# A change to a kernel

A Trainium2 kernel in Tile. Each change is traced through the code before it is run; then its result is given, and at the end why.

## The inputs

From the reference program:

~~~python
D_MODEL = 1024
BATCH = 1
SEQ = 2048
DEPTH = 1
HEAD_DIM = 64
N_Q_HEADS = 8
N_KV_HEADS = 2
Q_PER_KV = N_Q_HEADS // N_KV_HEADS
ATTN_WIDTH = N_Q_HEADS * HEAD_DIM
KV_WIDTH = N_KV_HEADS * HEAD_DIM
WINDOW = 128
ATTN_BLOCK = 128
ROPE_THETA = 10000.0
SSM_HEADS = 8
SSM_HEAD_DIM = 64
SSM_WIDTH = SSM_HEADS * SSM_HEAD_DIM
SSM_GROUPS = 2
HEADS_PER_GROUP = SSM_HEADS // SSM_GROUPS
D_STATE = 128
CONV_WIDTH = 4
CHUNK = 128
CONV_CH = SSM_WIDTH + 2 * SSM_GROUPS * D_STATE
MIX_WIDTH = ATTN_WIDTH + SSM_WIDTH
IN_PROJ = ATTN_WIDTH + 2 * KV_WIDTH + SSM_WIDTH + CONV_CH + SSM_HEADS
D_FF = -(-8 * D_MODEL // (3 * 256)) * 256
N_MOD = 6
EPS = 1e-6
kernel_name = "hymba_swa_sink_ssd_adaln_layer"
~~~

The reference program's inputs, by name, type and shape:

~~~text
x: float32 [1, 2048, 1024]
c: float32 [1, 1024]
positions: int32 [1, 2048]
w_ada: float32 [1, 1024, 6144]
b_ada: float32 [1, 6144]
norm1_w: float32 [1, 1024]
w_in: float32 [1, 1024, 2312]
conv_w: float32 [1, 4, 1024]
conv_b: float32 [1, 1024]
dt_bias: float32 [1, 8]
a_log: float32 [1, 8]
d_skip: float32 [1, 8]
attn_sinks: float32 [1, 8]
ssm_norm_w: float32 [1, 512]
w_out: float32 [1, 1024, 1024]
norm2_w: float32 [1, 1024]
w_gate_up: float32 [1, 1024, 5632]
w_down: float32 [1, 2816, 1024]
final_norm_w: float32 [1024]
~~~

## The kernel

This version passes the check below. Parts that the changes do not touch are left out, as marked.

~~~python
import math
from contextlib import ExitStack, nullcontext
from itertools import chain
import numpy as np
import concourse.bass as bass
import concourse.tile as tile
from concourse import mybir
from concourse.masks import make_identity
from concourse._compat import with_exitstack
F32 = mybir.dt.float32
F32R = mybir.dt.float32r
I32 = mybir.dt.int32
AF = mybir.ActivationFunctionType
ALU = mybir.AluOpType
P = 128
S = 2048
D = 1024
KT = D // P
T = 512
NB = S // T
NT = T // P
FF = 2816
NF = FF // P
KP = NF // 2
CHUNKS = ((0, 4), (4, 8), (8, 11))
EPS = 1e-6
NEG = -1e30
RAW, SPLIT = 5, 6
TMP, M1, M2, M4 = 8, 3, 8, 4
MIX, MIX2, MIX1, RATIO_UP = 0.78, 1.1, 1.25, 0.75
URGENT = 1000
HALF = 32
ROPE_THETA = 10000.0
# ... lines 34 to 36 left out
PI_IN = float(np.nextafter(np.float32(math.pi), np.float32(0)))
ROUND = 1.5 * 2.0 ** 23
@with_exitstack
def hymba_layer(ctx, tc, xT, xtok, pos, wada, wadk, vecs, rows, wq, wkv, wz, wx, wo, wgu, wd, outT):
    nc = tc.nc
    cst = ctx.enter_context(tc.tile_pool(name="cst", bufs=1))
    wt = ctx.enter_context(tc.tile_pool(name="wt", bufs=1))
    fw = ctx.enter_context(tc.tile_pool(name="fw", bufs=1))
    mixing, projecting, widening = ExitStack(), ExitStack(), ExitStack()
    sb = mixing.enter_context(tc.tile_pool(name="mix", bufs=1, side="right"))
    xp = widening.enter_context(tc.tile_pool(name="mxp", bufs=1))
    ip = projecting.enter_context(tc.tile_pool(name="inp", bufs=1, side="right"))
    pp = ctx.enter_context(tc.tile_pool(name="pp", bufs=1, space=bass.MemoryType.PSUM))
    dr = ctx.enter_context(tc.tile_pool(name="dr", bufs=1, space=bass.MemoryType.DRAM))
    def big(tag, bufs, dt=F32, pool=sb):
        return pool.tile([P, T], dt, name=tag, tag=tag, bufs=bufs)
    def pair(tag, bufs, dt=F32R, pool=sb):
        two = pool.tile([P, 2, T], dt, name=tag, tag=tag, bufs=bufs)
        return two[:, 0, :], two[:, 1, :]
    def bank(tag, bufs):
        return pp.tile([P, T], F32, name=tag, tag=tag, bufs=bufs)
    def dense():
        return bank("d", 4)
    def side_bank(i):
        return bank(("am", "at", "sm", "st")[i], 1)
    def tmp():
        return big("t", TMP, pool=fw)
    def sums(pool=fw):
        return big("acc", 1, pool=pool)
    class tiles:
        def __init__(self, pool, n1, n2, n4):
            self.pool, self.n1, self.n2, self.n4 = pool, n1, n2, n4
        def m1(self):
            return small([P, 2 * P], "m1", self.n1, pool=self.pool)
        def m2(self):
            return big("m2", self.n2, pool=self.pool)
        def m4(self):
            return self.pool.tile([P, 2, T], F32R, name="m4", tag="m4", bufs=self.n4)
    common, extra = tiles(sb, M1, M2, M4), tiles(xp, 3, 9, 4)
    def norm_bank():
        return dense()
    def small(shape, name, bufs=2, dt=F32, pool=sb):
        return pool.tile(shape, dt, name=name, tag=name, bufs=bufs)
    def const(shape, name, dt=F32, pool=sb):
        return pool.tile(shape, dt, name=name, tag=name, bufs=1)
# ... lines 82 to 87 left out
    conv_w = vec[:, 72:104].rearrange("p (c i) -> p c i", i=4)
# ... lines 89 to 109 left out
    for before in (amask[:, 0:P], amask[:, 2 * P:3 * P]):
# ... lines 111 to 117 left out
    def silu_rows():
        for i in range(2):
            dg, bk = tmp(), side_bank(i)
            for j in range(4):
                nc.vector.tensor_scalar(dg[:, j * P:(j + 1) * P], ident, ccol[:, 4 * i + j:4 * i + j + 1], 0.0,
                                        ALU.mult, ALU.add)
            nc.tensor.matmul(bk, ones, dg, start=True, stop=True)
            nc.scalar.copy(csil[:, i * T:(i + 1) * T], bk)
    def silu_columns():
        th = tmp()[:, 0:KT]
        nc.scalar.activation(th, ccol, AF.Tanh, scale=0.5)
        nc.vector.scalar_tensor_tensor(ccol, th, 1.0, ccol, ALU.add, ALU.mult)
    mod = const([P, 48], "mod", pool=cst)
    def ada(i, m):
        w = m().rearrange("p h t -> p (h t)").bitcast(F32)
        nc.sync.dma_start(w, wada[i])
        nc.vector.tensor_tensor_reduce(w, w, csil, 0.5, b_ada[:, i:i + 1], ALU.mult, ALU.add, mod[:, i:i + 1])
    def ada_loads(batch, ws):
        for w, src in zip(ws, wadk[batch]):
            nc.sync.dma_start(w.rearrange("p h t -> p (h t)"), src)
        return ws
    def ada_products(ws, out, ks):
        for k in ks:
            nc.tensor.matmul(out[0:1, :], ccol[:, k:k + 1], ws[k // 2][:, k % 2, :], start=k == 0, stop=k == KT - 1)
    def ada_columns(out, turned, d):
        line = tmp()[0:1, :]
        nc.scalar.copy(line, out[0:1, :])
        for j in range(4):
            nc.tensor.matmul(turned[:, 2 * j:2 * j + 2], line[:, j * P:(j + 1) * P], ones[0:1, 0:2], start=True, stop=True)
        got = turned[:, 0:8].rearrange("p (j k) -> p j k", k=2)[:, :, 0]
        for at, src in ((8 + d, got[:, 0:2]), (d, got[:, 2:4])):
            nc.vector.scalar_tensor_tensor(mod[:, at:at + 2], src, 0.5, b_ada[:, at:at + 2], ALU.mult, ALU.add)
        nc.vector.scalar_tensor_tensor(scl1[:, d:d + 2], mod[:, 8 + d:10 + d], 1.0, n1w[:, d:d + 2], ALU.add, ALU.mult)
    held_back = set()
    def urgent():
        return tc.high_priority(URGENT)
    def behind(engine):
        traced = nc.cur_bb.bb.instructions
        return tc.issue_after(next(i for i in reversed(traced) if i.engine == engine and i.name not in held_back))
# ... lines 157 to 162 left out
        for _ in range(2):
# ... lines 164 to 178 left out
        def work():
            return common.m2()[:, 0:n]
# ... lines 181 to 196 left out
    def rope_tables(angles):
        for dst, r in angles:
            nc.scalar.activation(dst, r, AF.Sin)
    def rsqrt(y, ms, n, eng=nc.vector, tag="rsq", pool=cst):
        scr = small([P, 3, n], tag, 1, pool=pool)
        a, b, xh = (scr[:, i, :] for i in range(3))
        nc.vector.tensor_scalar(a.bitcast(I32), ms.bitcast(I32), 1, None, ALU.logical_shift_right)
        nc.vector.tensor_scalar(y.bitcast(I32), a.bitcast(I32), -1.0, float(0x5F3759DF), ALU.mult, ALU.add)
        if eng is nc.gpsimd:
            eng.tensor_scalar(xh, ms, -0.5, 0.0, ALU.mult, ALU.add)
            for _ in range(3):
                eng.tensor_tensor(a, y, y, ALU.mult)
                eng.tensor_tensor(b, a, xh, ALU.mult)
                eng.tensor_scalar(a, b, 1.0, 1.5, ALU.mult, ALU.add)
                eng.tensor_tensor(y, a, y, ALU.mult)
            return
        for _ in range(3):
            nc.vector.tensor_tensor(a, y, y, ALU.mult)
            nc.vector.scalar_tensor_tensor(b, a, -0.5, ms, ALU.mult, ALU.mult)
            nc.vector.scalar_tensor_tensor(y, b, 1.5, y, ALU.add, ALU.mult)
    split_d = {}
    def weight(src, n, key, store, fresh=False):
        two = wt.tile([P, 2, 528], F32R, name="w", tag="w", bufs=SPLIT)
# ... lines 220 to 223 left out
        raw = wt.tile([P, 528], F32, name="raw", tag="raw", bufs=RAW)
# ... lines 225 to 227 left out
        if store:
            split_d[key] = dr.tile([P, 2, n], F32, name="w_" + "_".join(str(k) for k in key))
            nc.sync.dma_start(split_d[key], two[:, :, :n].bitcast(F32))
        return hi, lo
    def mm3(out, ahi, alo, bhi, blo, first, last):
        nc.tensor.matmul(out, ahi, bhi, start=first, stop=False)
        nc.tensor.matmul(out, ahi, blo, start=False, stop=False)
        mm3.last = nc.tensor.matmul(out, alo, bhi, start=False, stop=last)
    def square_into(acc, x, first, eng=nc.gpsimd, tmp=tmp):
        if first:
            nc.scalar.activation(acc, x, AF.Square)
        else:
            sq = tmp()[:, 0:x.shape[1]]
            nc.scalar.activation(sq, x, AF.Square)
            eng.tensor_tensor(acc, acc, sq, ALU.add)
    def rstd(acc, eng=nc.vector, st=None):
        st, n = norm_bank() if st is None else st, acc.shape[1] // P
        for t in range(n):
            nc.tensor.matmul(st[:, 2 * t:2 * t + 2], acc[:, t * P:(t + 1) * P], ones[:, 0:2], start=True, stop=True)
        return root_of(st, n, eng)
    def root_of(st, n, eng=nc.vector):
        ms = small([P, NT], "ms", 1, pool=cst)[:, 0:n]
        return root_of_sum(ms, n, eng, st[:, 0:2 * n].rearrange("p (t k) -> p t k", k=2)[:, :, 0])
    def root_of_sum(ms, n, eng=nc.vector, total=None):
        nc.vector.tensor_scalar(ms, ms if total is None else total, 1.0 / D, EPS, ALU.mult, ALU.add)
        y = small([P, NT], "rstd", 5, pool=cst)[:, 0:n]
        rsqrt(y, ms, n, eng)
        return y
    def quick_root(st, n, pool):
        scr = small([P, 4, NT], "qr", 2, pool=pool)
        ms, root, y, a = (scr[:, i, 0:n] for i in range(4))
        nc.vector.tensor_scalar(ms, st[:, 0:2 * n].rearrange("p (t k) -> p t k", k=2)[:, :, 0], 1.0 / D, EPS,
                                ALU.mult, ALU.add)
        nc.scalar.activation(root, ms, AF.Sqrt)
        nc.vector.reciprocal(y, root)
        nc.vector.tensor_tensor(a, y, y, ALU.mult)
        nc.vector.scalar_tensor_tensor(a, a, -0.5, ms, ALU.mult, ALU.mult)
        nc.vector.scalar_tensor_tensor(y, a, 1.5, y, ALU.add, ALU.mult)
        return y
    def diagonal(y):
        n = y.shape[1]
        dg = tmp()[:, 0:n * P]
        for t in range(n):
            nc.vector.tensor_scalar(dg[:, t * P:(t + 1) * P], ident, y[:, t:t + 1], 0.0, ALU.mult, ALU.add)
        return dg
    def spread(y, bc=None, dg=None):
        dg = diagonal(y) if dg is None else dg
        bc = (norm_bank() if bc is None else bc)[:, 0:dg.shape[1]]
        nc.tensor.matmul(bc, ones, dg, start=True, stop=True)
        return bc
    def modulated(x, bc, scale, shift, into):
        nc.vector.scalar_tensor_tensor(x, x, scale, bc, ALU.mult, ALU.mult)
        hi, lo = into
        nc.scalar.activation(hi, x, AF.Identity, bias=shift)
        nc.vector.scalar_tensor_tensor(lo, x, shift, hi.bitcast(F32), ALU.add, ALU.subtract)
        return hi, lo
    def load_x(b, d):
        x = tmp()
        load_x.last = nc.sync.dma_start(x, xT[b, d])
        return x
    def halved(two):
        return two[:, 0, :], two[:, 1, :]
    taken = [0]
    def operand():
        group = taken[0] // 4 % 3
        taken[0] += 1
        return pair(f"hl{group}", 4, pool=xp if group == 2 else ip)
# ... lines 295 to 302 left out
        ms = small([P, NT], "ms", 1, pool=cst)
# ... lines 304 to 315 left out
    q_d = [dr.tile([P, T], F32, name=f"q{t}") for t in range(S // P)]
    z_d = [dr.tile([P, T], F32, name=f"z{t}") for t in range(S // P)]
    kv_d = [dr.tile([P, 2 * P], F32, name=f"kv{t}") for t in range(S // P)]
    xs_d = [dr.tile([8, P, T], F32, name=f"xs{b}") for b in range(NB)]
    dt_of = {}
    def staged():
        return small([P, 256], "so", 6, pool=ip)
    def rope(dst, src, heads, gt, eng=nc.gpsimd):
        s4 = src.rearrange("p (h two j) -> p h two j", two=2, j=HALF)
        d4 = dst.rearrange("p (h two j) -> p h two j", two=2, j=HALF)
        tm = big("s", 3, pool=fw)[:, :heads * 64]
        t4 = tm.rearrange("p (h two j) -> p h two j", two=2, j=HALF)
        c = cos[:, gt, :].unsqueeze(1).broadcast_to([P, heads, HALF])
        s = sin[:, gt, :].unsqueeze(1).broadcast_to([P, heads, HALF])
        for i in range(2):
            nc.vector.tensor_tensor(d4[:, :, i, :], s4[:, :, i, :], c, ALU.mult)
            nc.vector.tensor_tensor(t4[:, :, i, :], s4[:, :, 1 - i, :], s, ALU.mult)
        for i, op in ((0, ALU.subtract), (1, ALU.add)):
            eng.tensor_tensor(d4[:, :, i, :], d4[:, :, i, :], t4[:, :, i, :], op)
# ... lines 335 to 349 left out
    def queries(b, h):
        yield from two_parts(b, h, "q", wq, lambda part, t, ps: query(b, part, t, ps))
    def query(b, part, t, ps):
        q = staged()
        rope(q, ps, 4, b * NT + t)
        nc.sync.dma_start(q_d[b * NT + t][:, part * 256:part * 256 + 256], q)
# ... lines 356 to 377 left out
    def first_columns(h):
# ... lines 379 to 393 left out
            key_value(0, t, ps, nc.vector)
        for t, ps in enumerate(qb):
            q = extra.m2()
            rope(q, ps, 8, t, nc.vector)
            nc.sync.dma_start(q_d[t], q)
    def key_value(b, t, ps, eng=nc.gpsimd):
        kv = staged()
        rope(kv[:, 0:P], ps[:, 0:P], 2, b * NT + t, eng)
        nc.scalar.copy(kv[:, P:2 * P], ps[:, P:2 * P])
        nc.vector.tensor_tensor(dt_of[b][:, t, :], ps[:, 2 * P:2 * P + 8], dt_bias, ALU.add)
        nc.sync.dma_start(kv_d[b * NT + t], kv)
    def keys_values(b, h, halves=(0, 1), bank_of=lambda i: dense()):
        if b and 0 in halves:
            dt_of[b] = small([P, NT, 8], "dt", 3)
        for half in halves:
            for t, ps in (yield from tokens(b, h, "kv", wkv, 264, (2 * half, 2 * half + 1), bank_of)):
                with urgent():
                    key_value(b, t, ps)
            yield
    def convolved(b, h):
        ending = []
        def end(c, cv, th, o):
            with behind(mybir.EngineType.Activation):
                nc.scalar.activation(th, cv, AF.Tanh)
            with behind(mybir.EngineType.DVE):
                nc.vector.scalar_tensor_tensor(o, th, 1.0, cv, ALU.add, ALU.mult)
            nc.sync.dma_start(xs_d[b][c], o)
        def evicted(c, ps):
            cin = small([P, T + 3], "cin", 2, pool=ip)
            nc.gpsimd.tensor_copy(cin[:, 0:3], halo[:, c, :])
            nc.scalar.copy(cin[:, 3:T + 3], ps)
            nc.gpsimd.tensor_copy(halo[:, c, :], cin[:, T:T + 3])
            cv, th, o = big("s", 3, pool=fw), big("s", 3, pool=fw), big("sx", 2, pool=ip)
            nc.scalar.activation(cv, cin[:, 0:T], AF.Identity, scale=conv_w[:, c, 0:1], bias=conv_b[:, c:c + 1])
            nc.vector.scalar_tensor_tensor(cv, ps, conv_w[:, c, 3:4], cv, ALU.mult, ALU.add)
            nc.scalar.activation(th, cin[:, 1:1 + T], AF.Copy, scale=conv_w[:, c, 1:2])
            nc.vector.scalar_tensor_tensor(th, cin[:, 2:2 + T], conv_w[:, c, 2:3], th, ALU.mult, ALU.add)
            nc.gpsimd.tensor_tensor(cv, cv, th, ALU.add)
            return c, cv, th, o
        for c in range(8):
            ps = dense()
            for half in range(2):
                if half:
                    if ending:
                        end(*ending.pop())
                    yield
                whi, wlo = weight(wx[c, half], T, ("x", c, half), b == 1)
                for i in range(4):
                    k = 4 * half + i
                    ws = slice(i * P, (i + 1) * P)
                    mm3(ps, whi[:, ws], wlo[:, ws], h[k][0], h[k][1], k == 0, k == KT - 1)
            with urgent():
                ending.append(evicted(c, ps))
            if c == 7:
                end(*ending.pop())
            yield
    def gated(b, h):
        def gate(part, t, ps):
            z, th = staged(), big("s", 3, pool=fw)[:, 0:256]
            nc.scalar.activation(th, ps, AF.Tanh, scale=0.5)
            nc.vector.scalar_tensor_tensor(z, th, 1.0, ps, ALU.add, ALU.mult)
            nc.sync.dma_start(z_d[b * NT + t][:, part * 256:part * 256 + 256], z)
        yield from two_parts(b, h, "z", wz, gate)
    spill = [dr.tile([8, P, T], F32, name=f"mix{b}") for b in range(NB)]
    mid = [dr.tile([8, P, T], F32, name=f"mid{b}") for b in range(NB)]
# ... lines 459 to 462 left out
    def steps(b):
# ... lines 464 to 468 left out
        nc.vector.scalar_tensor_tensor(u, x32, -1.0, x32, ALU.mult, ALU.max)
        nc.scalar.activation(u, u, AF.Exp, scale=-1.0)
        nc.vector.tensor_scalar(r, u, 2.0, None, ALU.add)
        nc.vector.reciprocal(r, r)
# ... lines 473 to 493 left out
    def bc64(v):
        return v.unsqueeze(2).broadcast_to([P, 8, 64])
    def by_head(x):
        return x.rearrange("p (h d) -> p h d", d=64)
    def attentions(b, m):
        late = []
        def values_of(sms, slots, t):
            got = {}
            def turn(half):
                pT = m.m4().bitcast(F32).rearrange("p h t -> p (h t)").rearrange("p (b j k) -> p b j k", b=4, j=2)
                for j in range(2):
                    transposed(sms[2 * half + j], pT, len(slots), j)
                yield
                if half == 0:
                    got["out"] = m.m2()
                values(got["out"], pT, slots, half)
                if half:
                    nc.sync.dma_start(spill[b][0:4, :, t * P:(t + 1) * P].rearrange("c p t -> p c t"),
                                      got["out"].rearrange("p (c t) -> p c t", c=4))
                yield
            return turn
        def load(t):
            q, kv = m.m2(), m.m1()
            nc.sync.dma_start(kv, kv_d[b * NT + t])
            nc.sync.dma_start(q, q_d[b * NT + t])
            return q, kv
        held, nxt = None, load(0)
        yield
        for t in range(NT):
            gt, (q, kv) = b * NT + t, nxt
            slot = gt % 2
            slots = [0] if gt == 0 else [0, 1]
            mask = amask[:, P:2 * P] if gt == 0 else amask[:, (1 - slot) * P:(3 - slot) * P]
            ps = bank("am", 1)
            nc.tensor.transpose(ps[:, 0:P], kv[:, 0:P], ident)
            nc.scalar.copy(k_ring[:, 0, slot, :], ps[:, 0:P])
            nc.vector.tensor_tensor(k_ring[:, 1, slot, :], ps[:, 0:P], k_ring[:, 0, slot, :].bitcast(F32), ALU.subtract)
            ps = bank("at", 1)
            for j in range(4):
                nc.tensor.transpose(ps[:, j * P:(j + 1) * P], q[:, j * P:(j + 1) * P], ident)
            qT = m.m4()
            qhi, qlo = qT[:, 0, :], qT[:, 1, :]
            nc.scalar.activation(qhi, ps, AF.Copy, scale=0.125)
            nc.vector.scalar_tensor_tensor(qlo, ps, 0.125, qhi.bitcast(F32), ALU.mult, ALU.subtract)
            st = small([P, 4, 8], "ast", 1)
            yield
            sms = []
            for pair_of in range(2):
                sms.extend(scores(m, st, qhi, qlo, slots, mask, pair_of))
                probabilities(st, sms, slots, pair_of)
                if pair_of and t + 1 < NT:
                    nxt = load(t + 1)
                yield
                if held:
                    yield from held(pair_of)
            load_values(kv, slot)
            held = values_of(sms, slots, t)
        for half in range(2):
            yield from held(half)
    def load_values(kv, slot):
        nc.gpsimd.tensor_copy(v_ring[:, slot, :], kv[:, P:2 * P])
# ... lines 555 to 577 left out
    def probabilities(st, sms, slots, pair_of):
# ... lines 579 to 589 left out
        for e, i in enumerate(heads):
            sm = sms[i // 2][:, i % 2, 0:ns, :]
            nc.scalar.activation(sm, sm, AF.Copy, scale=den[:, e:e + 1])
    def transposed(sm, pT, ns, at):
        ps = bank(("am", "at")[at], 1)
        for s in range(ns):
            for r in range(2):
                nc.tensor.transpose(ps[:, (2 * s + r) * P:(2 * s + r + 1) * P], sm[:, r, s, :], ident)
        ps = ps[:, :2 * P * ns].rearrange("p (b k) -> p b k", k=P)
        nc.scalar.copy(pT[:, 0:2 * ns, at, :], ps)
    def values(out, pT, slots, half):
        po = bank("am", 1)[:, 0:2 * P]
        for s, slot in enumerate(slots):
            for r in range(2):
                rs = slice(r * 64, (r + 1) * 64)
                nc.tensor.matmul(po[rs, :], v_ring[:, slot, rs], pT[:, 2 * s + r].rearrange("p j q -> p (j q)"),
                                 start=s == 0, stop=s == len(slots) - 1)
        nc.scalar.copy(out[:, half * 2 * P:(half + 1) * 2 * P], po)
    def ssds(b, stepping, m):
        def load(t):
            xl = m.m4().bitcast(F32).rearrange("p h t -> p (h t)").rearrange("p (c t) -> p c t", c=8)
            z, ts = m.m2(), slice(t * P, (t + 1) * P)
            nc.sync.dma_start(xl, xs_d[b][:, :, ts].rearrange("c p t -> p c t"))
            nc.sync.dma_start(z, z_d[b * NT + t])
            return [xl[:, c, :] for c in range(8)], z
        nxt = load(0)
        dt, ahi, alo, ex = yield from stepping
        yield
        ub = upper.unsqueeze(1).broadcast_to([P, 4, P])
        dst, out = spill[b], None
        def factors(t, g):
            hs, u = slice(4 * g, 4 * g + 4), m.m4()
            uhi, ulo = u[:, 0, :], u[:, 1, :]
            nc.vector.tensor_tensor(uhi.rearrange("p (h l) -> p h l", h=4), ub,
                                    ahi[:, t, hs].bitcast(F32).unsqueeze(2).broadcast_to([P, 4, P]), ALU.mult)
            nc.gpsimd.tensor_tensor(ulo.rearrange("p (h l) -> p h l", h=4), ub,
                                    alo[:, t, hs].unsqueeze(2).broadcast_to([P, 4, P]), ALU.mult)
            return uhi, ulo
        def decays(u, cbt):
            sg = bank("sm", 1)
            nc.tensor.matmul(sg, later_r, u[0], start=True, stop=False)
            nc.tensor.matmul(sg, later_r, u[1], start=False, stop=True)
            dm = m.m2()
            nc.scalar.activation(dm, sg, AF.Exp)
            d3 = dm.rearrange("p (h l) -> p h l", h=4)
            nc.vector.tensor_tensor(d3, d3, cbt.unsqueeze(1).broadcast_to([P, 4, P]), ALU.mult)
            return dm
        def normed(y, rs):
            for g in range(2):
                gs = slice(g * 256, (g + 1) * 256)
                nc.scalar.activation(y[:, gs], y[:, gs], AF.Copy, scale=rs[:, g:g + 1])
        def turned(y, o, ts):
            ps = bank("st", 1)
            for c in range(4):
                nc.tensor.transpose(ps[:, c * P:(c + 1) * P], y[:, c * P:(c + 1) * P], ident)
            o3 = o.rearrange("p (c t) -> p c t", c=4)
            for c in range(4):
                nc.scalar.activation(o3[:, c, :], ps[:, c * P:(c + 1) * P], AF.Copy, scale=snw[:, c:c + 1])
            nc.sync.dma_start(dst[4:8, :, ts].rearrange("c p t -> p c t"), o3)
        for t in range(NT):
            ts = slice(t * P, (t + 1) * P)
            x, z = nxt
            ecs, edte, etot = (ex[:, i, t, :] for i in range(3))
            u = factors(t, 0)
            ps = bank("st", 1)
            for c in range(4):
                nc.tensor.transpose(ps[:, c * P:(c + 1) * P], x[c], ident)
            xdt, xsd, xdte = m.m2(), m.m2(), m.m2()
            nc.vector.tensor_tensor(by_head(xdt), by_head(ps), bc64(dt[:, t, :]), ALU.mult)
            nc.vector.tensor_tensor(by_head(xsd), by_head(ps), bc64(d_skip), ALU.mult)
            nc.gpsimd.tensor_tensor(by_head(xdte), by_head(xdt), bc64(edte), ALU.mult)
            ps = bank("sm", 1)
            for g in range(2):
                nc.tensor.matmul(ps[:, g * P:(g + 1) * P], x[4 + g], x[6 + g], start=True, stop=True)
            cbt = m.m1().rearrange("p (g l) -> p g l", g=2)
            nc.vector.tensor_tensor(cbt, ps[:, 0:2 * P].rearrange("p (g l) -> p g l", g=2),
                                    upper.unsqueeze(1).broadcast_to([P, 2, P]), ALU.mult)
            yield
            ps = bank("st", 1)
            for g in range(2):
                nc.tensor.transpose(ps[:, g * P:(g + 1) * P], x[4 + g], ident)
            btok = m.m1()
            nc.scalar.copy(btok, ps[:, 0:2 * P])
            ms = [decays(u, cbt[:, 0, :])]
            u = factors(t, 1)
            if out:
                normed(out[0], out[3])
            yield
            if out:
                turned(*out[:3])
                yield
            ms.append(decays(u, cbt[:, 1, :]))
            if t + 1 < NT:
                nxt = load(t + 1)
            old = carry["state"]
            if old is not None:
                y = m.m2()
                yo = bank("st", 1)
                for g in range(2):
                    nc.tensor.matmul(yo[:, g * 256:(g + 1) * 256], x[6 + g], old[:, g * 256:(g + 1) * 256],
                                     start=True, stop=True)
                nc.vector.tensor_tensor(by_head(y), by_head(yo), bc64(ecs), ALU.mult)
                nc.gpsimd.tensor_tensor(y, y, xsd, ALU.add)
            else:
                y = xsd
            yield
            st = bank("st", 1)
            for g in range(2):
                nc.tensor.matmul(st[:, g * 256:(g + 1) * 256], btok[:, g * P:(g + 1) * P],
                                 xdte[:, g * 256:(g + 1) * 256], start=True, stop=True)
            new = big("state", 2)
            if old is not None:
                nc.gpsimd.tensor_tensor(by_head(new), by_head(old), bc64(etot), ALU.mult)
                nc.vector.tensor_tensor(new, new, st, ALU.add)
            else:
                nc.vector.tensor_copy(new, st)
            carry["state"] = new
            yield
            yd = bank("sm", 1)
            for h in range(8):
                nc.tensor.matmul(yd[:, h * 64:(h + 1) * 64], ms[h // 4][:, h % 4 * P:(h % 4 + 1) * P],
                                 xdt[:, h * 64:(h + 1) * 64], start=True, stop=True)
            nc.vector.tensor_tensor(y, y, yd, ALU.add)
            nc.vector.scalar_tensor_tensor(y, y, 0.5, z, ALU.mult, ALU.mult)
            ss = small([P, 2], "ss", 1)
            o = m.m2()
            for g in range(2):
                nc.scalar.activation(o[:, g * 256:(g + 1) * 256], y[:, g * 256:(g + 1) * 256], AF.Square,
                                     accum_out=ss[:, g:g + 1])
            nc.vector.tensor_scalar(ss, ss, 1.0 / 256, EPS, ALU.mult, ALU.add)
            rs = small([P, 2], "rs", 2)
            rsqrt(rs, ss, 2, nc.vector if t == NT - 1 else nc.gpsimd, "rss", sb)
            out = (y, o, ts, rs)
            yield
        yield
        normed(out[0], out[3])
        yield
        turned(*out[:3])
        yield
    def mixed(b, mix, cs, into):
        got = []
        for c in cs:
            hi, lo = into(c)
            nc.sync.dma_start(lo.bitcast(F32), spill[b][c])
            got.append((hi, lo))
        def split():
            for n, (hi, lo) in enumerate(got):
                nc.scalar.activation(hi, lo.bitcast(F32), AF.Copy)
                nc.vector.tensor_tensor(lo, lo.bitcast(F32), hi.bitcast(F32), ALU.subtract)
                mix.append((hi, lo))
                if n % 2:
                    yield
        return split()
    def out_proj(b, y_of, mix, bank_of, acc, norm=None, each=lambda c: None):
        nxt = load_x(b, 0) if b < 2 else None
        for c in range(KT):
            ps, x = bank_of(c), nxt
            for half in range(2):
                if half:
                    if b > 1:
                        x = load_x(b, c)
                    else:
                        nxt = load_x(b, c + 1) if c < KT - 1 else None
                    yield
                whi, wlo = weight(wo[c, half], T, ("o", c, half), b == 0, b > 1)
                for i in range(4):
                    k = 4 * half + i
                    ws = slice(i * P, (i + 1) * P)
                    mm3(ps, whi[:, ws], wlo[:, ws], mix[k][0], mix[k][1], k == 0, k == KT - 1)
            nc.vector.scalar_tensor_tensor(x, ps, gate1[:, c:c + 1], x, ALU.mult, ALU.add)
            nc.sync.dma_start(mid[b][c], x)
            square_into(acc, x, c == 0, nc.vector if b < 2 else nc.gpsimd)
            each(c)
            yield
        def root():
            y_of[b] = rstd(acc, st=norm and norm())
# ... lines 766 to 772 left out
    act_d = [{n: dr.tile([KP, P, T], F32, name=f"act{s}_{n}") for n in ("b11", "b21", "b22", "t1", "t2", "t3", "t4")}
             for s in range(2)]
    held = {}
    def halves(x, eng):
        two = wt.tile([P, 2, 528], F32R, name="w", tag="w", bufs=SPLIT)
        hi, lo = two[:, 0, 0:T], two[:, 1, 0:T]
        nc.scalar.activation(hi, x, AF.Copy)
        eng.tensor_tensor(lo, x, hi.bitcast(F32), ALU.subtract)
        return hi, lo
    def load_w(src):
        raw = wt.tile([P, 528], F32, name="raw", tag="raw", bufs=RAW)[:, 0:T]
        nc.sync.dma_start(raw, src)
        return raw
    def operand_tiles(ops, pool, names, bufs=None):
        for n in names:
            ops[n] = [pair("b", bufs or 4 * len(names), pool=pool) for _ in range(4)]
    def fetched_mid(s, k, which):
        h = {}
        for i, j in which:
            x = h[i, j] = tmp()
            scaled.last = nc.sync.dma_start(x, mid[2 * s + j][k + 4 * i])
        return h
    def scaled(s, k, bc, which, h=None):
        h = h or fetched_mid(s, k, which)
        for i, j in which:
            d, x = k + 4 * i, h[i, j]
            nc.vector.scalar_tensor_tensor(x, x, scl2[:, d:d + 1], bc[j], ALU.mult, ALU.mult)
        return h
    def shifted(into, x, sh):
        hi, lo = into
        nc.scalar.activation(hi, x, AF.Identity, bias=sh)
        nc.vector.scalar_tensor_tensor(lo, x, sh, hi.bitcast(F32), ALU.add, ALU.subtract)
    def kept(into, x, eng=nc.gpsimd):
        hi, lo = into
        nc.scalar.activation(hi, x, AF.Copy)
        eng.tensor_tensor(lo, x, hi.bitcast(F32), ALU.subtract)
    def shift_of(k, i):
        return sh2[:, k + 4 * i:k + 4 * i + 1]
    def operands_first(s, ops, bc, halves=(0, 1)):
# ... lines 812 to 814 left out
        for k in range(4):
            nxt = fetched_mid(s, k + 1, which) if k < 3 else None
            with behind(mybir.EngineType.DVE):
                h = scaled(s, k, bc, which, x)
            x = nxt
            for i in halves:
                nc.sync.dma_start(scaled_d[s][i][k], h[i, 0])
# ... lines 822 to 824 left out
    scaled_d = [[[dr.tile([P, T], F32, name=f"scaled{s}{i}{k}") for k in range(4)] for i in range(2)] for s in range(2)]
    scaled_01 = [dr.tile([P, T], F32, name=f"scaled01{k}") for k in range(4)]
    def fetched_scaled(src, x=None):
        x = tmp() if x is None else x
        nc.sync.dma_start(x, src)
        return x
    def operands_between(s, ops, bc):
        def load(k):
            return fetched_mid(s, k, ((0, 1),)), fetched_scaled(scaled_d[s][0][k])
        nxt = load(0)
# ... lines 835 to 843 left out
    raw_d = [[dr.tile([P, T], F32, name=f"raw_{n}{k}") for n in ("b22", "t3", "t2", "t4")] for k in range(4)]
    def sums_ahead(s, bc):
        def load(k):
            h = fetched_mid(s, k, ((1, 1),))
            for at, src in (((0, 1), scaled_01[k]), ((0, 0), scaled_d[s][0][k]), ((1, 0), scaled_d[s][1][k])):
                h[at] = fetched_scaled(src)
            return h
        def summed(k, h):
            with behind(mybir.EngineType.DVE):
                scaled(s, k, bc, ((1, 1),), h)
            t3, t2, t4 = h[0, 1], h[0, 0], h[1, 0]
            nc.vector.scalar_tensor_tensor(t3, h[1, 1], dsh[:, k:k + 1], h[0, 1], ALU.add, ALU.subtract)
            nc.vector.scalar_tensor_tensor(t2, h[0, 0], shift_of(k, 0), t3, ALU.add, ALU.add)
            nc.vector.scalar_tensor_tensor(t4, h[1, 0], shift_of(k, 1), t2, ALU.add, ALU.subtract)
            return h[1, 1], t3, t2, t4
        held = [load(0)]
# ... lines 860 to 873 left out
    def operands_kept(ops):
        for n, src in zip(("t2", "t3", "b22", "t4"), (2, 1, 0, 3)):
            got = []
            for k in range(3):
                x = tmp()
                scaled.last = nc.sync.dma_start(x, raw_d[k][src])
                got.append(x)
            for k, x in enumerate((*got, sums_ahead.last[n])):
                if n == "b22":
                    shifted(ops[n][k], x, shift_of(k, 1))
                else:
                    kept(ops[n][k], x, nc.gpsimd if n == "t4" else nc.vector)
# ... lines 886 to 904 left out
    def product(out, a, b, first, ks=range(4)):
        for k in ks:
            ks = slice(k * P, (k + 1) * P)
            ahi, alo = a[0][:, ks], a[1][:, ks]
            bhi, blo = b[k]
            nc.tensor.matmul(out, ahi, bhi, start=first and k == 0, stop=False, skip_group_check=True)
            nc.tensor.matmul(out, ahi, blo, start=False, stop=False, skip_group_check=True)
            mm3.last = nc.tensor.matmul(out, alo, bhi, start=False, stop=k == 3, skip_group_check=True)
# ... lines 913 to 935 left out
        nc.scalar.activation(g1, pa, AF.Tanh, scale=0.5)
# ... lines 937 to 948 left out
        def turn(i):
            if not fresh:
                out, w, name, new = turns[i]
                product(out, w, ops[name], new)
        def keep(name, x):
            nc.sync.dma_start(act_d[s][name][f // 2], x)
# ... lines 955 to 963 left out
        nc.scalar.activation(g2, u2, AF.Tanh, scale=0.5)
# ... lines 965 to 988 left out
    sum_d = {n: dr.tile([4, P, KP * P], F32, name=f"wd_{n}") for n in ("s1", "s2", "s3", "s4")}
    first_d = dr.tile([4, P, T], F32, name="first_d")
# ... lines 991 to 1008 left out
    def tokens_of(s, name, pool, n):
        for k in range(KP):
            hi, lo = pair("a", n, pool=pool)
            raw = lo.bitcast(F32)
            nc.sync.dma_start(raw, act_d[s][name][k])
            nc.scalar.activation(hi, raw, AF.Copy)
            nc.vector.tensor_tensor(lo, raw, hi.bitcast(F32), ALU.subtract)
            yield hi, lo
    def steps_of(act, src, banks, new, done):
        for c, (lo, hi) in ((c + e, chunk) for c in (0, 2) for chunk in CHUNKS for e in range(2)):
# ... lines 1019 to 1021 left out
            raw = wt.tile([P, 528], F32, name="raw", tag="raw", bufs=RAW)[:, 0:n]
            nc.sync.dma_start(raw, src(c)[:, lo * P:hi * P])
            two = wt.tile([P, 2, 528], F32R, name="w", tag="w", bufs=SPLIT)
# ... lines 1025 to 1035 left out
    class pairs:
        def __init__(self, s):
            self.s, self.x, self.u2, self.u3, self.banks, self.acc = s, {}, {}, {}, {}, {}
            self.pool = None
        def residual(self, i, j, c):
            x = self.x[i, j, c] = big("x2", 16, pool=self.pool) if self.pool else tmp()
            nc.sync.dma_start(x, mid[2 * self.s + j][c + 4 * i])
            return x
# ... lines 1044 to 1047 left out
            def of(c):
                return sum_d[src][c] if isinstance(src, str) else wd[c + 4 * src[0], src[1]]
            def gate(i, c):
                return gate2[:, c + 4 * i:c + 4 * i + 1]
            def added(i, j, c, y):
                x = self.x[i, j, c]
                nc.vector.scalar_tensor_tensor(x, y, gate(i, c), x, ALU.mult, ALU.add)
            def spilled(i, j, c):
                nc.sync.dma_start(mid[2 * s + j][c + 4 * i], self.x.pop((i, j, c)))
            def squared(i, j, c):
                if j not in self.acc:
                    self.acc[j] = sums()
                    square_into(self.acc[j], self.x[i, j, c], True)
                else:
                    square_into(self.acc[j], self.x[i, j, c], False)
# ... lines 1063 to 1107 left out
        def tiles(self, j):
            return [self.x[i, j, c] for i in range(2) for c in range(4)]
        def last(self, act, of, gate):
# ... lines 1111 to 1117 left out
            def ready(c):
                for lo, hi in CHUNKS:
                    n = (hi - lo) * P
                    raw = wt.tile([P, 528], F32, name="raw", tag="raw", bufs=RAW)[:, 0:n]
                    nc.sync.dma_start(raw, of(c)[:, lo * P:hi * P])
                    w0, w1 = (x[:, 0:n] for x in pair("a", KP + 1, pool=pool))
                    nc.scalar.activation(w0, raw, AF.Copy)
                    nc.vector.tensor_tensor(w1, raw, w0.bitcast(F32), ALU.subtract)
                    kept_w[c, lo] = w0, w1
            def summed(part, x, first, end):
                for t in range(m):
                    nc.tensor.matmul(accs[part][:, 2 * t:2 * t + 2], x[:, t * P:(t + 1) * P], ones[:, 0:2],
                                     start=first and t == 0, stop=end and t == m - 1, skip_group_check=True)
# ... lines 1131 to 1182 left out
    def norm_of(b):
        if b in finish_of:
            with tc.issue_after(mm3.last.ins):
                next(finish_of[b], None)
    def drain(side):
        for _ in side:
            pass
    def opening():
# ... lines 1191 to 1199 left out
        st = side_bank(2)
# ... lines 1201 to 1207 left out
        def fetched(kp):
            raws = [wt.tile([P, 528], F32, name="raw", tag="raw", bufs=RAW)[:, 0:n] for n in (T, T, 528)]
            for raw, src in zip(raws, (wq[0][kp], wq[1][kp], wkv[kp])):
                fetched.last = nc.sync.dma_start(raw, src)
            return raws
        def rows_of(d, tile):
            got = [tile().rearrange("p h t -> p (h t)").bitcast(F32) for _ in range(2)]
            for w, i in zip(got, (8 + d, d)):
                nc.sync.dma_start(w, wada[i])
            return got
        def reduced(i, w):
            nc.vector.tensor_tensor_reduce(w, w, csil, 0.5, b_ada[:, i:i + 1], ALU.mult, ALU.add, mod[:, i:i + 1])
        def scale_of(d):
            nc.vector.scalar_tensor_tensor(scl1[:, d:d + 1], mod[:, 8 + d:9 + d], 1.0, n1w[:, d:d + 1],
                                           ALU.add, ALU.mult)
        def vectors(d, rows):
            reduced(8 + d, rows[0])
            reduced(d, rows[1])
            scale_of(d)
        def pair_ready(kp, raws):
            ds, ws, xs = (2 * kp, 2 * kp + 1), [], []
            for raw in raws:
                two = wt.tile([P, 2, 528], F32R, name="w", tag="w", bufs=SPLIT)
# ... lines 1231 to 1250 left out
        for _ in range(4):
            taken[0] += 1
            spare.append(ip.tile([P, 2, T], F32R, name="hl0", tag="hl0", bufs=4).bitcast(F32))
# ... lines 1254 to 1293 left out
    def rest_of_ada():
        for i in (*range(16, 24), *range(32, 40), *range(24, 32), *range(40, 48)):
            yield from ada_later(i)
            if i == 39:
                nc.vector.scalar_tensor_tensor(scl2, mod[:, 32:40], 1.0, n2w, ALU.add, ALU.mult)
            if i == 31:
                nc.vector.tensor_tensor(dsh, sh2[:, 4:8], sh2[:, 0:4], ALU.subtract)
        nc.vector.tensor_scalar(gate2, gate2, 0.5, None, ALU.mult)
    y_of, sides, due, pending, ada_rest = {}, [], [0.0], [], []
    def tick(ratio):
        for entry in list(pending):
            entry[0] -= 1
            if entry[0] == 0:
                pending.remove(entry)
                entry[1]()
        if ada_rest:
            next(ada_rest[0], None)
        due[0] += ratio
        while due[0] >= 1.0:
            due[0] -= 1.0
            with urgent():
                while sides and next(sides[0], sides) is sides:
                    sides.pop(0)
    def beside(main, ratio):
        for i, _ in enumerate(main):
            yield i
            tick(ratio(i) if callable(ratio) else ratio)
    def run(main, ratio):
        drain(beside(main, ratio))
    def finish(last):
        while last in sides:
            if next(sides[0], sides) is sides:
                sides.pop(0)
    def both(*gens):
        live = list(gens)
        while live:
            for g in list(live):
                if next(g, g) is g:
                    live.remove(g)
                else:
                    yield
    stepping = {}
    def prepared(b):
        before = len(nc.cur_bb.bb.instructions)
        stepping[b] = steps(b)
        next(stepping[b])
        held_back.update(i.name for i in nc.cur_bb.bb.instructions[before:])
    def norm_ahead(b, at):
        h = []
        g = norm1(b, h)
        next(g)
        pending.extend([[n, lambda: next(g)] for n in at])
        return h
    def take(g, n):
        for _ in range(n):
            next(g)
    with tc.manual_schedule(engines={mybir.EngineType.PE}):
        with tc.issue_after(first_done.ins):
# ... lines 1352 to 1354 left out
            with tc.issue_after(last_fetched.ins):
                nxt = norm_ahead(1, (10, 13, 15, 19, 22))
            pending.append([14, lambda: rope_tables(rope_angles(NT, S // P))])
        prepared(0)
        att = attentions(0, common)
        pending.append([10, lambda: next(att)])
        run(convolved(0, h), 0)
        sides.append(att)
        run(gated(0, h), MIX)
        mix0 = both(att, ssds(0, stepping[0], extra))
        sides[:] = [mix0]
        h = nxt
        nxt = norm_ahead(2, (14, 18, 20, 30, 33))
        run(queries(1, h), MIX)
        run(keys_values(1, h), MIX)
        prepared(1)
        run(convolved(1, h), MIX)
        run(gated(1, h), MIX)
        mix1 = both(attentions(1, common), ssds(1, stepping[1], extra))
        sides.append(mix1)
        h = nxt
        ada_rest.append(rest)
        run(queries(2, h), MIX2)
        run(keys_values(2, h), MIX2)
        prepared(2)
        nxt = norm_ahead(3, (8, 13, 22, 34, 37))
        run(convolved(2, h), MIX2)
        finish(mix0)
        mix = []
        g = gated(2, h)
        take(g, 4)
        for _ in range(4):
            tick(MIX2)
        split = mixed(0, mix, range(KT), lambda c: operand())
        for _ in beside(g, MIX1):
            next(split, None)
        drain(split)
        run(out_proj(0, y_of, mix, lambda c: dense(), sums()), MIX1)
        h = nxt
        run(queries(3, h), MIX1)
        run(keys_values(3, h), MIX1)
        mix = []
        finish(mix1)
        sides.append(attentions(2, common))
        conv = convolved(3, h)
        widening.close()
        early = ctx.enter_context(ExitStack())
        bp = early.enter_context(tc.tile_pool(name="b0", bufs=1, reuse_waits="tile"))
        split = mixed(1, mix, range(KT), lambda c: pair("b", 12, pool=bp))
        ops = {}
        operand_tiles(ops, bp, ("b11",), 12)
        for i in range(6):
            take(conv, 1)
            tick(0.5)
            if i > 1:
                next(split, None)
            if i == 1:
                dg = diagonal(y_of[0])
            if i == 3:
                bcs = [spread(y_of[0], bc=side_bank(2), dg=dg)]
        drain(split)
        prepared(3)
        firsts = operands_first(0, ops, bcs, (0,))
        for i in beside(out_proj(1, y_of, mix, lambda c: dense(), sums()), 0.5):
            if i % 3 == 0:
                next(firsts, None)
        drain(firsts)
        operand_tiles(ops, bp, ("b21", "t1"), 12)
        firsts = operands_first(0, ops, bcs, (1,))
        for i in beside(chain(conv, gated(3, h)), 0.5):
            if i == 4:
                dg = diagonal(y_of[1])
            if i == 5:
                drain(firsts)
# ... lines 1429 to 1435 left out
        drain(rest)
    sides.extend([attentions(3, common), ssds(2, stepping[2], common), ssds(3, stepping[3], common)])
    projecting.close()
    def quads(s, ops, banks, behind, before_last=None):
        for f in range(NF):
            if before_last and f == NF - 1:
                before_last()
            yield from quad(s, f, ops, banks(f), f == 0, f == behind)
    bp = early.enter_context(tc.tile_pool(name="b0l", bufs=1, reuse_waits="tile"))
# ... lines 1445 to 1448 left out
    for _ in beside(main, lambda i: RATIO_UP if i >= 6 else 0):
        if not sides:
            break
    finish(sides[-1] if sides else None)
    mixing.close()
    outputs = ExitStack()
    op = outputs.enter_context(tc.tile_pool(name="op", bufs=1, side="right", reuse_waits="tile"))
    mixes, ops = {2: [], 3: []}, {}
    def output(b, bank_of, each=lambda c: None):
        yield from out_proj(b, y_of, mixes[b], bank_of, sums(op), lambda: side_bank(2), each)
    def loaded(b, c):
        hi, lo = pair("mo", 11, pool=op)
        m = lo.bitcast(F32)
        nc.sync.dma_start(m, spill[b][c])
        nc.scalar.activation(hi, m, AF.Copy)
        nc.vector.tensor_tensor(lo, m, hi.bitcast(F32), ALU.subtract)
        mixes[b].append((hi, lo))
    def first_output():
        for c in range(KT):
            loaded(2, c)
            if c % 2:
                yield
        yield from output(2, lambda c: side_bank(c % 2), lambda c: loaded(3, c - 5) if c > 4 else None)
    def second_output():
        for c in range(3, KT):
            loaded(3, c)
        yield
        yield from output(3, lambda c: dense())
    def first_operands():
        bc = big("bc", 1, pool=op)
        nc.scalar.copy(bc, spread(y_of[2], bc=side_bank(3)))
        yield from operands_first(1, ops, [bc])
    def last_operands():
        bcs = [spread(y_of[2 + j], bc=side_bank(j)) for j in range(2)]
        yield from operands_last(1, ops, bcs)
    first = first_output()
    sides.append(first)
    drain(beside(main, 0.5))
    early.close()
    dn = ctx.enter_context(tc.tile_pool(name="dn", bufs=1, reuse_waits="tile"))
    down0, down1 = pairs(0), pairs(1)
    def ring(s, name, pool, n):
        act = []
        return act, (act.append(x) for x in tokens_of(s, name, pool, n))
    with tc.tile_pool(name="b1", bufs=1, reuse_waits="tile") as bp, ExitStack() as late:
# ... lines 1494 to 1496 left out
        for i, _ in enumerate(first):
            if i % 2:
                next(coming, None)
        next(second)
        sides[:] = [first_operands()]
        for _ in beside(second, 0.3):
            next(coming, None)
        drain(coming)
        finish(sides[0] if sides else None)
        outputs.close()
        bp = late.enter_context(tc.tile_pool(name="b1l", bufs=1, reuse_waits="tile"))
        operand_tiles(ops, bp, ("t1", "b22", "t3", "t2", "t4"))
        sides.append(last_operands())
        for name, after in (("b11", "b21"), ("b21", "t4"), ("t4", None)):
            nxt, coming = ring(0, after, dn, KP) if after else (None, None)
# ... lines 1512 to 1520 left out
        sums_of = weight_sums(ctx.enter_context(tc.tile_pool(name="wsum", bufs=1, side="right", reuse_waits="tile")))
        for i, _ in enumerate(quads(1, ops, lambda f: [side_bank(i) if f % 2 else dense() for i in range(4)], 0)):
# ... lines 1523 to 1528 left out
    dn2 = ctx.enter_context(tc.tile_pool(name="dn2", bufs=1, reuse_waits="tile"))
# ... lines 1530 to 1534 left out
        nxt, coming = ring(todo[at + 1][0].s, todo[at + 1][1], *rings[(at + 1) % 2]) if at + 1 < len(todo) else (None, ())
# ... lines 1536 to 1545 left out
_OUTS = [((1, S, D), "float32")]
def _layout(x, c, positions, w_ada, b_ada, norm1_w, w_in, conv_w, conv_b, dt_bias, a_log, d_skip, attn_sinks,
            ssm_norm_w, w_out, norm2_w, w_gate_up, w_down, final_norm_w):
    a = np.ascontiguousarray
# ... lines 1550 to 1565 left out
    def moving(m, n):
        return m.reshape(4, 2, P, -1, n).transpose(3, 0, 2, 1, 4).reshape(-1, 4, P, 2 * n)
# ... lines 1568 to 1570 left out
    def chunks(m, n):
        return m.reshape(2, 4, P, n, P).transpose(3, 0, 2, 1, 4).reshape(n, 2, P, 512)
# ... lines 1573 to 1580 left out
def build(nc, arrays):
    args = [nc.dram_tensor(f"in_{n}_dram", v.shape, mybir.dt.from_np(v.dtype), kind="ExternalInput").ap()
            for n, v in arrays.items()]
    out = nc.dram_tensor("out_0_dram", (NB, KT, P, T), F32, kind="ExternalOutput").ap()
    with tile.TileContext(nc, schedule_with_timeline_sim=True) as tc:
        hymba_layer(tc, *args, out)
def kernel(**inputs):
    import concourse.bacc as _bacc
    from concourse.bass_utils import run_bass_kernel_spmd as _run
    arrays = _layout(**{k: np.asarray(v) for k, v in inputs.items()})
    nc = _bacc.Bacc("TRN2", target_bir_lowering=False, num_devices=1, dynamic_dma_scratch_size=1024)
    build(nc, arrays)
    r = _run(nc, [{f"in_{n}_dram": v for n, v in arrays.items()}], core_ids=[0])
    got = r.results[0]["out_0_dram"]
    return np.ascontiguousarray(got.transpose(0, 3, 1, 2)).reshape(1, S, D)
~~~

## The check

Each version is built for the chip and then run in the instruction-level simulator with its race detector on. The run must end, and the outputs must be finite and agree with the reference within bounds. A version can fail by a data race, a semaphore race, a deadlock, NaN or inf, wrong values, a read of memory that it has not written, or a refusal by the build. The simulator fills memory that was never written with NaN and refuses most reads of bytes that still belong to an earlier tile. Tile gives a tile its slot at its first write; tiles of one tag take their slots in the order in which the code first writes them, while other ready work may be reordered; a deadlock over slots is found when the kernel is built.

## Change 1, to the kernel above

~~~diff
--- before.py
+++ after.py
@@ -412,24 +412,24 @@
             yield
     def convolved(b, h):
         ending = []
-        def end(c, cv, th, o):
+        def end(c, cv, o):
             with behind(mybir.EngineType.Activation):
-                nc.scalar.activation(th, cv, AF.Tanh)
+                nc.scalar.activation(o, cv, AF.Tanh)
             with behind(mybir.EngineType.DVE):
-                nc.vector.scalar_tensor_tensor(o, th, 1.0, cv, ALU.add, ALU.mult)
+                nc.vector.scalar_tensor_tensor(o, o, 1.0, cv, ALU.add, ALU.mult)
             nc.sync.dma_start(xs_d[b][c], o)
         def evicted(c, ps):
             cin = small([P, T + 3], "cin", 2, pool=ip)
             nc.gpsimd.tensor_copy(cin[:, 0:3], halo[:, c, :])
             nc.scalar.copy(cin[:, 3:T + 3], ps)
             nc.gpsimd.tensor_copy(halo[:, c, :], cin[:, T:T + 3])
-            cv, th, o = big("s", 3, pool=fw), big("s", 3, pool=fw), big("sx", 2, pool=ip)
+            cv, o = big("s", 3, pool=fw), big("sx", 2, pool=ip)
             nc.scalar.activation(cv, cin[:, 0:T], AF.Identity, scale=conv_w[:, c, 0:1], bias=conv_b[:, c:c + 1])
             nc.vector.scalar_tensor_tensor(cv, ps, conv_w[:, c, 3:4], cv, ALU.mult, ALU.add)
-            nc.scalar.activation(th, cin[:, 1:1 + T], AF.Copy, scale=conv_w[:, c, 1:2])
-            nc.vector.scalar_tensor_tensor(th, cin[:, 2:2 + T], conv_w[:, c, 2:3], th, ALU.mult, ALU.add)
-            nc.gpsimd.tensor_tensor(cv, cv, th, ALU.add)
-            return c, cv, th, o
+            nc.scalar.activation(o, cin[:, 1:1 + T], AF.Copy, scale=conv_w[:, c, 1:2])
+            nc.vector.scalar_tensor_tensor(o, cin[:, 2:2 + T], conv_w[:, c, 2:3], o, ALU.mult, ALU.add)
+            nc.gpsimd.tensor_tensor(cv, cv, o, ALU.add)
+            return c, cv, o
         for c in range(8):
             ps = dense()
             for half in range(2):
@@ -672,12 +672,9 @@
             nc.scalar.copy(btok, ps[:, 0:2 * P])
             ms = [decays(u, cbt[:, 0, :])]
             u = factors(t, 1)
+            yield
             if out:
                 normed(out[0], out[3])
-            yield
-            if out:
-                turned(*out[:3])
-                yield
             ms.append(decays(u, cbt[:, 1, :]))
             if t + 1 < NT:
                 nxt = load(t + 1)
@@ -691,8 +688,12 @@
                 nc.vector.tensor_tensor(by_head(y), by_head(yo), bc64(ecs), ALU.mult)
                 nc.gpsimd.tensor_tensor(y, y, xsd, ALU.add)
             else:
-                y = xsd
-            yield
+                y = m.m2()
+                nc.gpsimd.tensor_copy(y, xsd)
+            yield
+            if out:
+                turned(*out[:3])
+                yield
             st = bank("st", 1)
             for g in range(2):
                 nc.tensor.matmul(st[:, g * 256:(g + 1) * 256], btok[:, g * P:(g + 1) * P],
@@ -721,9 +722,11 @@
             rsqrt(rs, ss, 2, nc.vector if t == NT - 1 else nc.gpsimd, "rss", sb)
             out = (y, o, ts, rs)
             yield
-        yield
+        for _ in range(2):
+            yield
         normed(out[0], out[3])
-        yield
+        for _ in range(2):
+            yield
         turned(*out[:3])
         yield
     def mixed(b, mix, cs, into):
@@ -1393,10 +1396,12 @@
         h = nxt
         run(queries(3, h), MIX1)
         run(keys_values(3, h), MIX1)
-        mix = []
-        finish(mix1)
+        mix, conv, begun = [], convolved(3, h), 0
+        while mix1 in sides:
+            take(conv, 1)
+            tick(1.0)
+            begun += 1
         sides.append(attentions(2, common))
-        conv = convolved(3, h)
         widening.close()
         early = ctx.enter_context(ExitStack())
         bp = early.enter_context(tc.tile_pool(name="b0", bufs=1, reuse_waits="tile"))
@@ -1404,7 +1409,8 @@
         ops = {}
         operand_tiles(ops, bp, ("b11",), 12)
         for i in range(6):
-            take(conv, 1)
+            if i >= begun:
+                take(conv, 1)
             tick(0.5)
             if i > 1:
                 next(split, None)
~~~

### Trace

1. The diff, hunk by hunk.
 - `convolved`: the `th` tile of tag "s" (3 buffers, `fw`) goes. `o` of tag "sx" (2 buffers, `ip`) now holds the second tap sum, then the tanh, then the result.
 - `ssds`, first hunk: `normed` moves behind a yield, and `turned` (PE transposes into bank "st", DMA out) is taken from before the second `decays`.
 - `ssds`, second hunk: for `old is None`, `y` becomes its own "m2" tile filled by a GpSimd copy. `turned` now stands after the `yo`/`y` block.
 - `ssds` tail: two more yields.
 - Driver: `finish(mix1)` becomes a loop that takes `conv` steps and ticks 1.0, counting `begun`. The later loop takes `conv` only if `i >= begun`.

2. `convolved`, values. `o` is written by `nc.scalar.activation(o, cin[:, 1:1 + T], AF.Copy, ...)`, then gets tap 2 added, then is read by `nc.gpsimd.tensor_tensor(cv, cv, o, ALU.add)`. In `end`, tanh of `cv` overwrites `o`, and `(o + 1) * cv` is written over `o`. Every tensor operand of these instructions on `o` is SBUF fp32 of [128, 512]. Same-index in-place use on DVE reads element i before writing it. The GpSimd read before the ACT overwrite is a cross-engine WAR that Tile tracks from tile accesses. The arithmetic is unchanged.

3. `convolved`, slots. Does an early first write of `o` need a third "sx" slot? At channel c, `end(*ending.pop())` for c-1 runs at half 1, before `evicted(c, ps)`. So when `o(c)` is first written, `o(c-1)` has its DMA traced and `o(c-2)` is older still. Two slots turn over: c=0 slot A, c=1 slot B, c=2 waits for the DMA of c=0, which depends on nothing later. At c=7 `end` follows directly. Tag "s" only loses a tile. These slots close.

4. `ssds`, operands. `nc.gpsimd.tensor_copy(y, xsd)` is SBUF to SBUF, which GpSimd may do; `xsd` was written by DVE from PSUM under that name. Legal, and it takes one more "m2" slot at t=0 while `xsd` is released after the copy.

5. "m2" tiles of the passing version, middle trip t=1. `extra = tiles(xp, 3, 9, 4)` gives 9 slots and `common` gives `M2` = 8. Live on entry: y0, o0, z1 (loaded by `nxt = load(t + 1)` in t=0), 3 in all. Then `xdt, xsd, xdte` make 6, and dm0 from `decays(u, cbt[:, 0, :])` makes 7. `turned` then lets y0 and o0 go: 5. dm1 makes 6, z2 makes 7, y1 makes 8. The peak is 8, which fits both pools and agrees with the constants.

6. The new order, t=0 in the `extra` pool. z0, xdt, xsd, xdte, dm0, dm1, z1, y0: 8 live at the copy. xsd goes after the copy, xdte after the `st` matmuls, xdt, dm0 and dm1 after `yd`, z0 after the 0.5 multiply. o0 then finds a slot. At the end of the trip y0, o0, z1 stay. This trip fits.

7. The new order, t=1. Entry: y0, o0, z1 = 3. xdt, xsd, xdte = 6. dm0 = 7. `normed(out[0], out[3])` only scales y0 in place and releases nothing. dm1 = 8. `nxt = load(t + 1)` writes z2 = 9, the last slot. Then `carry["state"]` is set, so `y = m.m2()` asks for a tenth, whose first write is `nc.vector.tensor_tensor(by_head(y), by_head(yo), bc64(ecs), ALU.mult)`.

8. Can any of the nine be released before that write? Each one's last reader:
 - y0: the transposes in `turned`; o0: the DMA of `o3` in `turned`. Both are now traced after y1.
 - z1: `scalar_tensor_tensor(y, y, 0.5, z, ...)`, which reads y1.
 - xdt, dm0, dm1: the `yd` matmuls, later on PE.
 - xsd: `nc.gpsimd.tensor_tensor(y, y, xsd, ALU.add)`, which needs y1 written.
 - xdte: the `st` matmuls, later on PE.
 - z2: the next trip.

9. Could `turned` still run ahead of the write of y1, since non-PE work may be reordered? Its first action is `ps = bank("st", 1)` with transposes on PE. PE stands under `tc.manual_schedule`, so these follow the `yo` matmuls. Tag "st" has one bank, and `yo` holds it until its reader, the very `tensor_tensor` that writes y1, has run. So turned(y0) waits for the bank of yo, yo waits for the DVE write, and the DVE write waits for a slot that turned(y0) would free. The `st` matmuls queue behind the same bank and behind `turned`, and `yd` comes after them on PE. The cycle is closed.

10. Could z2 give way and leave the ninth slot to y1? z2's first write, `nc.sync.dma_start(z, z_d[b * NT + t])`, precedes y1's in the code, and tiles of one tag get their slots in that order. So y1 cannot overtake z2. Other users of `extra.m2`, such as `first_columns`, could only take slots, never add any. For `ssds(2, ..., common)` and `ssds(3, ...)` only 8 slots exist, and counted in code order z2 itself would already be the ninth tile.

11. The last trip, t=3, has no load: counted in code order, 3 + 3 + 2 + y3 = 9, which would fit `extra` but is above the 8 of `common`. It is not reached, since t=1 of `ssds(0, ...)` stops first.

12. Driver loop. `conv` has 16 yields (8 channels, 2 each). `while mix1 in sides` takes one per pass; how many passes remain depends on earlier ticks and on left-out yields in `two_parts` and `tokens`. Should `begun` pass 16, `next` would raise while tracing. This cannot be counted from the printed lines and stays only possible. `begun` up to 6 leaves the later loop consistent; the tail yields of `ssds` only shift ticks.

13. Weighing. The `convolved` rewrite closes by the order of `end` before `evicted`. The moved `turned` raises the "m2" demand to ten live tiles against nine, with every release behind the tenth tile's first write; that holds on every schedule and is met at t=1 of the first SSD block. The forecast is a slot deadlock found when the kernel is built.

Verdict before the run: it deadlocks (chance of passing: 4 in 100).

### Result

The version deadlocked.

~~~text
DeadlockException: Deadlock detected!
Tile m1_5029 (needed by I-5030, InstDMACopy from kernel.py::517) is waiting for a slot of tag 'm1' (without tag= or offset=, a tile's tag is its name) of pool 'mix' (bufs=3); all of that tag's slots are held by m1_2145, m1_3103, m1_4777.
Tile dtv_2611 (needed by I-2628, InstTensorScalarPtr from kernel.py::480) is waiting for a slot of tag 'dtv' (without tag= or offset=, a tile's tag is its name) of pool 'mix' (bufs=1); all of that tag's slots are held by dtv_998.
Tile m2_3141 (needed by I-3145, InstTensorTensor from kernel.py::688) is waiting for a slot of tag 'm2' (without tag= or offset=, a tile's tag is its name) of pool 'mxp' (bufs=9); all of that tag's slots are held by m2_2491, m2_2494, m2_2808, m2_2915, m2_2916, m2_2917, m2_3033, m2_3134, m2_3138.
Tile m4_4201 (needed by I-4202, InstTensorTensor from kernel.py::623) is waiting for a slot of tag 'm4' (without tag= or offset=, a tile's tag is its name) of pool 'mxp' (bufs=4); all of that tag's slots are held by m4_3137, m4_3606, m4_3721, m4_3797.
Tile raw_5768 (needed by I-5769, InstDMACopy from kernel.py::225) is waiting for a slot of tag 'raw' (without tag= or offset=, a tile's tag is its name) of pool 'wt' (bufs=5); all of that tag's slots are held by raw_5578, raw_5621, raw_5667, raw_5698, raw_5733.
Tile hl0_3544 (needed by I-3546, InstActivation from kernel.py::281) is waiting for a slot of tag 'hl0' (without tag= or offset=, a tile's tag is its name) of pool 'inp' (bufs=4); all of that tag's slots are held by hl0_1441, hl0_1445, hl0_1449, hl0_1453.
Tile st_3243 (needed by I-3244, InstMatmult from kernel.py::644) is waiting for a slot of tag 'st' (without tag= or offset=, a tile's tag is its name) of pool 'pp' (bufs=1); all of that tag's slots are held by st_3142.
[cut]
~~~

## Trying a fix

Steps 7 to 10 found it: m2_3141 is y1 at line 688, the tenth tile of pool mxp; its nine holders run from m2_2491 to z2, m2_3138. st_3243 at line 644 is turned's bank, behind st_3142, yo's. The message is cut after it.

~~~diff
--- before.py
+++ after.py
@@ -677,4 +677,7 @@
                 normed(out[0], out[3])
             ms.append(decays(u, cbt[:, 1, :]))
+            if out:
+                turned(*out[:3])
+                yield
             if t + 1 < NT:
                 nxt = load(t + 1)
@@ -692,7 +695,4 @@
                 nc.gpsimd.tensor_copy(y, xsd)
             yield
-            if out:
-                turned(*out[:3])
-                yield
             st = bank("st", 1)
             for g in range(2):
~~~

At t=1 dm1 makes eight "m2" tiles; turned then frees y0 and o0 before z2 and y1, which bring it back to eight. That fits mxp and the 8 of common. Bank "st" goes to turned before yo. The yield count stays, so begun is unchanged, and tracing already got past its loop. The separate first y also peaks at eight. What remains is a second fault hidden in the earlier convolution steps or the left-out lines. Chance of passing: 83 in 100.

The patched version passed the check.

The run confirms that `turned` between the second decay and the load leaves enough "m2" slots; the patched version was not run on a chip. The patch cures the fault. It gives up one part of the change, `turned` after the `yo`/`y` block, while `turned` still follows the second decay. The separate first `y`, the `convolved` rewrite and the `begun` loop passed together with it, so none is proven alone. The printed code shows no second place to mend.

## Why change 1 failed

A tile takes its slot at its first write, as the check above states, and keeps it until its last access. That second half is Tile's release rule, and the message agrees with it by listing the slots as still held. Before the change, `turned` stood before the second decay and the load, so the carried tiles y0 and o0 could be released before the slots of dm1, z2 and y1 were needed. The other waiting tags are likely consequences.

On a chip. The build stops while the instructions are being ordered, so no program exists and nothing reaches a chip.

The trace in hindsight. The forecast was right and so was its cause. Steps 7 to 9 decided it and hold. Step 12 stayed open because yields in `two_parts` and `tokens` are left out; the patched version keeps the `begun` loop and passes, so the loop did not overrun `conv` there. The same pass supports steps 2 to 4, since the `convolved` rewrite and the copied first `y` are kept. The claims on `common` in steps 10 and 11 were not met separately in the failing build.

To carry over. When a change moves the block that last reads a trip's carried tiles, recount the live tiles of that tag at every first write between the old and the new place, on a middle trip with its prefetch. Check too whether the moved block needs a PSUM bank whose release depends on the tile that is waiting.
